# A change to a kernel

A Trainium2 kernel in raw Bass. Each change is traced through the code before it is run; then its result is given, and at the end why.

## The inputs

From the reference program:

~~~python
D_MODEL = 2048
BATCH = 1
SEQ = 512
DEPTH = 2
N_MIXERS = 2
BLOCK = 128
NEG_INF = -1e30
RMS_EPS = 1e-6
FOX_HEAD_DIM = 64
FOX_HEADS = D_MODEL // FOX_HEAD_DIM
FOX_WIDTH = FOX_HEADS * FOX_HEAD_DIM
FOX_IN = 4 * FOX_WIDTH + FOX_HEADS
SWA_HEAD_DIM = 64
SWA_Q_HEADS = D_MODEL // SWA_HEAD_DIM
SWA_KV_HEADS = SWA_Q_HEADS // 8
SWA_GROUP = SWA_Q_HEADS // SWA_KV_HEADS
SWA_WINDOW = 128
SWA_WIDTH = SWA_Q_HEADS * SWA_HEAD_DIM
SWA_KV_WIDTH = SWA_KV_HEADS * SWA_HEAD_DIM
SWA_IN = 2 * SWA_WIDTH + 2 * SWA_KV_WIDTH
ROPE_THETA = 500000.0
ROT_DIM = SWA_HEAD_DIM // 4
N_FOX_LAYERS = (DEPTH + 1) // 2
N_SWA_LAYERS = DEPTH // 2
DEPTH_2 = 1
CHUNK = 64
D_RWKV = D_MODEL // 2
D_HGRN = D_MODEL - D_RWKV
RWKV_HEAD = 64
RWKV_HEADS = D_RWKV // RWKV_HEAD
DECAY_RANK = max(32, int(round(1.8 * D_RWKV ** 0.5 / 32)) * 32)
A_RANK = max(32, int(round(1.8 * D_RWKV ** 0.5 / 32)) * 32)
VRES_RANK = max(32, int(round(1.3 * D_RWKV ** 0.5 / 32)) * 32)
HGRN_EXPAND = 128
def setup_inputs(seed=0):
    out = dict(first_inputs(seed))
    for name, value in second_inputs(seed + 1).items():
        if name != "x":
            out[name + "_2"] = value
    return out
def setup_inputs(seed=0):
    import zlib
    import numpy as np
    out = dict(_drawn_inputs(seed))
    spreads = {}
    factors = {'norm_g': 6.604,
     'swa_sinks': 34.329,
     'final_g': 2.683,
     'w_decay_up_2': 8.0,
     'a0_2': 7.577,
     'a_up_2': 2.82,
     'k_k_2': 45.332,
     'k_a_2': 6.186,
     'ln_x_w_2': 20.57,
     'ln_x_b_2': 47.664,
     'g_norm_w_2': 15.595,
     'ln_b_2': 2.809}
    for name, (base, spread) in spreads.items():
        noise = np.random.default_rng([zlib.crc32(name.encode()), seed]).standard_normal(out[name].shape)
        drawn = base * np.exp(spread * noise) if base else spread * noise
        out[name] = __import__('jax').numpy.asarray(drawn.astype(out[name].dtype))
    for name, factor in factors.items():
        out[name] = (out[name] * factor).astype(out[name].dtype)
    return out
~~~

## The kernel

This version passes the check below. Parts that the changes do not touch are left out, as marked.

~~~python
from contextlib import ExitStack
import numpy as np
import concourse.bass as bass
from concourse import mybir
F32 = mybir.dt.float32
BF16 = mybir.dt.bfloat16
U8 = mybir.dt.uint8
ALU = mybir.AluOpType
ACT = mybir.ActivationFunctionType
AX_X = mybir.AxisListType.X
P = 128
D = 2048
SEQ = 512
# ... lines 14 to 18 left out
GH = N // HD
# ... lines 20 to 22 left out
CH = 128
NCH = SEQ // CH
# ... lines 25 to 39 left out
def at(i, rate, k):
    return k if i is None else i * rate + k
def build(nc, a, out):
    with ExitStack() as ctx:
# ... lines 44 to 63 left out
        class Carve:
            def __init__(self, region, at_=0):
                self.region, self.at = region, at_
            def __call__(self, *shape, dt=F32):
                n = int(np.prod(shape))
                words = n if dt == F32 else (n * 2 + 3) // 4
                v = self.region[:, self.at:self.at + words]
                self.at += words
                assert self.at <= self.region.shape[1], self.at
# ... lines 73 to 83 left out
        taken = [sem("taken0"), sem("taken1")]
# ... lines 85 to 93 left out
        def barrier(name, eng):
            phases[name] += 1
            eng.drain().then_inc(phase_end[name], 1)
            for other, s in phase_end.items():
                if other != name:
                    eng.wait_ge(s, phases[name])
        class Steps:
            def __init__(self, eng, s):
                self.eng, self.s, self.base, self.n, self.i, self.rate = eng, s, 0, 0, None, 0
            def __call__(self, ins):
                self.n += 1
                ins.then_inc(self.s, 1)
                self.eng.wait_ge(self.s, at(self.i, self.rate, self.base + self.n))
            def enter(self, i, rate):
                self.base += self.n
                self.n, self.i, self.rate = 0, i, rate
            def leave(self, rounds):
                assert self.n == self.rate, f"steps per round: {self.n}, not {self.rate}"
                self.base, self.n, self.i = self.base + rounds * self.rate, 0, None
        class Gemm:
            def __init__(self, tally, i=None, jrate=0, urate=0):
                self.t, self.i, self.jr, self.ur, self.u = tally, i, jrate, urate, 0
# ... lines 116 to 122 stand in the diff
                return banks[n % 2], taken[n % 2]
            def product(self, eng, j):
                eng.wait_ge(gemm_done, at(self.i, self.jr, self.t.jobs + j + 1))
# ... lines 126 to 132 stand in the diff
        class Turns:
            def __init__(self, tally, i=None, rate=0):
                self.t, self.i, self.rate, self.n = tally, i, rate, 0
            def claim(self, eng):
                n = self.n
                self.n += 1
                eng.wait_ge(tr_out[n % 2], at(self.i, self.rate // 2, self.t.turns // 2 + n // 2))
                return banks[6 + n % 2]
            def wait(self, eng, n):
                eng.wait_ge(tr_done, at(self.i, self.rate, self.t.turns + n + 1))
                return banks[6 + n % 2], tr_out[n % 2]
            def wait_out(self, eng, n):
                eng.wait_ge(tr_out[n % 2], at(self.i, self.rate // 2, self.t.turns // 2 + n // 2 + 1))
# ... lines 146 to 148 left out
        class Slots:
            def __init__(self, i=None, rate=0):
                self.i, self.rate, self.n = i, rate, 0
            def wait(self, pe, s):
                k = PE_T.slots + s
                pe.wait_ge(w_full[k % SLOTS], at(self.i, 16 * self.rate // SLOTS, 16 * (k // SLOTS + 1)))
# ... lines 155 to 192 left out
        masks = ws[:, nm.at:nm.at + MASKS * P].bitcast(mybir.dt.int32)
# ... lines 194 to 225 left out
        def norm_out_t(eng, tr, t, dst, par):
            for q in range(4):
                turn = 4 * t + q
                if turn % 2 == par:
                    bank, out_sem = tr.wait(eng, turn)
                    to = chan(dst)[:, 4 * q:4 * q + 4, t * P:(t + 1) * P]
                    frm = bank[:].rearrange("p (k s) -> p k s", k=4)
                    (eng.activation(to, frm, ACT.Copy) if par == 0 else eng.tensor_copy(to, frm)).then_inc(out_sem, 1)
        def norm_out(eng, n, dst, par, tally):
            tr = Turns(tally)
            for t in range(TT):
                norm_out_t(eng, tr, t, dst, par)
# ... lines 238 to 321 left out
        UNITS = GH * TT
        s_done = {m: sem(f"scores_done_{m}") for m in ("fox", "swa")}
        max_ready = {m: sem(f"max_ready_{m}") for m in ("fox", "swa")}
        probs = {m: sem(f"probs_ready_{m}") for m in ("fox", "swa")}
        av_done = {m: sem(f"av_done_{m}") for m in ("fox", "swa")}
        y_ready = {m: sem(f"y_ready_{m}") for m in ("fox", "swa")}
# ... lines 328 to 333 left out
        nmax, rsum, den, rden = ac(UNITS), ac(UNITS), ac(UNITS), ac(UNITS)
        both = ac.at
        kt_, vt, c3g, ones3 = ac(4, N), ac(TT, N), ac(GH, N, dt=BF16), ac(P, dt=BF16)
        ac.at = both
# ... lines 338 to 340 left out
        sinkb, sk8, nsk8, nmax2, esink = ac(FOX_HEADS), ac(GH), ac(GH), ac(UNITS), ac(UNITS)
# ... lines 342 to 346 left out
        TR = {"fox": UNITS + 4, "swa": UNITS + 10}
        def attn_pe(pe, m, ht):
            with pe.Fori(0, GROUPS) as i:
# ... lines 350 to 368 left out
                        mm.then_inc(tr_done, 1)
                    pe.wait_ge(q_in, i + 1)
                    for ct in range(4):
                        bank = tr.claim(pe)
                        for t in range(TT):
                            mm = pe.transpose(bank[:, t * P:(t + 1) * P], qtok[:, t, ct * P:(ct + 1) * P], ident[:])
                        mm.then_inc(tr_done, 1)
                    for n in (4, 5):
                        tr.wait_out(pe, n)
                def scores(u):
# ... lines 379 to 385 stand in the diff
                        pe.matmul(bank[:, 0:nk], ones3, c3g[:, h, 0:nk], start=False, stop=False)
                    wide = P if m == "fox" or b == 0 else 2 * P
# ... lines 388 to 394 stand in the diff
                    mm.then_inc(tr_done, 1)
                obank = {}
                def values(u):
                    h, b = divmod(u, TT)
                    k0, nk = keys(m, b)
                    if b == 0:
                        obank[h] = g.claim(pe)
                    tr.wait_out(pe, T0[m] + u)
                    for kb in range(nk // P):
                        v = vt[:, k0 // P + kb, h * HD:(h + 1) * HD] if m == "fox" else kvtok[:, k0 // P + kb, HD:2 * HD]
                        mm = pe.matmul(obank[h][:, b * HD:(b + 1) * HD], probt[:, u % 2, kb * P:(kb + 1) * P], v,
                                       start=(kb == 0), stop=(kb == nk // P - 1))
                    mm.then_inc(av_done[m], 1)
                for n in range(UNITS + 3):
                    if n < UNITS:
                        scores(n)
                    if 2 <= n < UNITS + 2:
# ... lines 412 to 418 stand in the diff
                        mm = pe.transpose(bank[:, ct * P:(ct + 1) * P], yt[:, t, ct * P:(ct + 1) * P], ident[:])
                    mm.then_inc(tr_done, 1)
                assert g.u == JR[m][1] and tr.n == TR[m]
            g.close(GROUPS, *JR[m]), sl.close(GROUPS), tr.close(TR[m], GROUPS)
# ... lines 423 to 429 stand in the diff
                else:
                    eng.activation(probt[:, u % 2, 0:nk], bank[:, 0:nk], ACT.Copy).then_inc(out_sem, 1)
        def y_out(eng, i, m, tr, dst):
            for t in range(TT):
                if t % 2 == (eng is nc.vector):
                    bank, out_sem = tr.wait(eng, T0[m] + UNITS + t)
                    to = chan(dst)[:, bass.ds(i * 4, 4), t * P:(t + 1) * P]
                    frm = bank[:].rearrange("p (k s) -> p k s", k=4)
                    (eng.tensor_copy(to, frm) if eng is nc.vector else
                     eng.activation(to, frm, ACT.Copy)).then_inc(out_sem, 1)
        def attn_act(act, st, m, dst):
            with act.Fori(0, GROUPS) as i:
# ... lines 442 to 445 left out
                        bank, out_sem = g.product(act, ct)
                        st(act.activation(qz[0:HD, ct, 0, :], bank[0:HD, :], ACT.Copy, scale=0.125))
                        act.activation(qz[HD:P, ct, 1, :], bank[HD:P, :], ACT.Copy, scale=0.125).then_inc(out_sem, 1)
                    for t in range(TT):
                        bank, out_sem = g.product(act, 8 + t)
                        act.activation(vt[:, t, :], bank[:], ACT.Copy).then_inc(out_sem, 1)
                else:
                    for t in range(TT):
                        bank, out_sem = g.product(act, t)
                        act.activation(kvtok[:, t, :], bank[:, 0:P], ACT.Copy).then_inc(out_sem, 1)
# ... lines 456 to 462 stand in the diff
                if m == "swa":
                    bank, out_sem = tr.wait(act, 0)
                    act.activation(kt2[:, 0:2 * P], bank[:, 0:2 * P], ACT.Copy).then_inc(out_sem, 1)
                    for ct in (0, 2):
                        bank, out_sem = tr.wait(act, 2 + ct)
                        st(act.activation(qz[0:HD, ct, 0, :], bank[0:HD, :], ACT.Copy))
                        act.activation(qz[HD:P, ct, 1, :], bank[HD:P, :], ACT.Copy).then_inc(out_sem, 1)
                for n in range(UNITS + 2):
                    if n < UNITS:
                        h, b = divmod(n, TT)
                        nk = keys(m, b)[1]
                        act.wait_ge(max_ready[m], i * UNITS + n + 1)
                        act.wait_ge(tr_done, at(i, TR[m], ACT_T.turns + (T0[m] + n - 2 if n >= 3 else 0)))
                        act.activation(prob[:, n % 3, 0:nk], banks[2 + n % 4][:, 0:nk], ACT.Exp,
                                       bias=(nmax if m == "fox" else nmax2)[:, n:n + 1],
                                       accum_out=rsum[:, n:n + 1]).then_inc(probs[m], 1)
# ... lines 479 to 486 left out
        def attn_dve(dve, st, m, dst):
# ... lines 488 to 491 left out
            with dve.Fori(0, GROUPS) as i:
# ... lines 493 to 519 left out
                        g.wait_taken(dve, j)
                    rope(qtok.rearrange("p t (h d) -> p t h d", h=GH), GH).then_inc(q_in, 1)
                for t in range(TT):
                    bank, out_sem = g.product(dve, JR[m][0] - 4 + t)
                    dve.wait_ge(sig_in[m], i * 4 + t + 1)
                    dve.tensor_tensor(gate[:, t, :], bank[:], gate[:, t, :], ALU.mult).then_inc(out_sem, 1)
                if m == "swa":
                    bank, out_sem = tr.wait(dve, 1)
                    dve.tensor_copy(kt2[:, 2 * P:4 * P], bank[:, 0:2 * P]).then_inc(out_sem, 1)
                    for ct in (1, 3):
                        bank, out_sem = tr.wait(dve, 2 + ct)
# ... lines 531 to 538 stand in the diff
                        st(dve.tensor_tensor(den[:, c], rsum[:, c], esink[:, c], ALU.add))
                    st(dve.reciprocal(rden[:, c], (den if m == "swa" else rsum)[:, c]))
                    bank, out_sem = g.bank(JR[m][0] + h)
                    dve.tensor_tensor(yt[:, :, h * HD:(h + 1) * HD],
                                      bank[:, 0:TT * HD].rearrange("p (t d) -> p t d", t=TT),
                                      rden[:, c].unsqueeze(2).broadcast_to([P, TT, HD]), ALU.mult).then_inc(out_sem, 1)
                for n in range(UNITS + 5):
                    if n < UNITS:
                        h, b = divmod(n, TT)
                        nk = keys(m, b)[1]
                        dve.wait_ge(s_done[m], i * UNITS + n + 1)
# ... lines 550 to 556 left out
                    if 2 <= n < UNITS + 2:
                        attn_turn_out(dve, i, m, tr, n - 2)
                    if n >= 8 and n % 4 == 0:
                        head_out(n // 4 - 2)
                for j in (GH - 2, GH - 1):
                    g.wait_taken(dve, JR[m][0] + j)
                dve.tensor_tensor(yt, yt, gate, ALU.mult).then_inc(y_ready[m], 1)
                y_out(dve, i, m, tr, dst)
            st.leave(GROUPS)
            g.close(GROUPS, *JR[m]), tr.close(TR[m], GROUPS)
        def attn_pool(pool, st, m):
            if m == "fox":
# ... lines 569 to 575 stand in the diff
                pool.dma_start(cos_, a["cos"]).then_inc(rope_in, 16)
# ... lines 577 to 583 stand in the diff
        NH = HALF // HD
        wa_ready, sh_ready = sem("wa_ready"), sem("shifted")
        rw_in, sq_ready, cc_ready = sem("rw_params_in"), sem("kk_squared"), sem("decay_sums_ready")
        ea_in_ready, exps_ready, ea_ready = sem("decay_before_ready"), sem("exps_ready"), sem("decay_before_exp")
        bk_ready, bz_ready, rkr_ready = sem("b_and_k_ready"), sem("bz_and_kz_ready"), sem("rkr_ready")
        zsig, prep_done, round_done = sem("z_sigmoid"), sem("prep_done"), sem("rwkv_round_done")
        ch_done, ch_act, ch_dve = sem("chunk_products"), sem("chunk_out_act"), sem("chunk_out_dve")
        o_sq, o_root, o_ready = sem("o_var_ready"), sem("o_root"), sem("o_ready")
        vsh_ready = sem("v_shifted")
        rc_ = Carve(ws)
        kz, vtm, btm, ktm = rc_(CT, 2, SEQ), rc_(TT, HALF), rc_(TT, HALF), rc_(TT, HALF)
# ... lines 595 to 601 left out
        omka, gexp, bonus = rc_(CT), rc_(CT, NCH), rc_(TT, NH)
        osum, ovar, oroot, orstd = rc_(TT * NH), rc_(TT * NH), rc_(TT * NH), rc_(TT * NH)
        wa_mu = rc_(1)
        shared_at = rc_.at
        lw, cs_, cc, ep, em, ea, asg, kk, sq = [rc_(SEQ) for _ in range(9)]
        rc_.at = shared_at
# ... lines 608 to 610 left out
        rc_.at = shared_at
        w_wa = rc_(KT, P)
        rc2 = Carve(r2, 8 * SEQ)
        ar, bz = rc2(CT, NCH, 2, P), rc2(CT, 2, SEQ)
# ... lines 615 to 627 left out
        def keep_where(dve, to, mask, frm):
            dve.sem_inc(held, 1)
# ... lines 630 to 647 left out
            act.activation(wa[0:RANK, :], wa[0:RANK, :], ACT.Tanh).then_inc(wa_ready, 1)
        ROUNDS = RW // HALF
        RJ, RT_ = (16, 16), 8
        CHUNK = [(f"G{h}", 2 + h % 2, "dve") for h in range(NH)] + [("L", 4, "dve")]
        for lv in range(1, LEVELS):
            CHUNK += [(f"W{lv}", 5, "act")] + [(f"X{lv}", 2, "dve")] * (lv < LEVELS - 1) + [(f"T{lv}", 3, "dve")]
        CHUNK += [("R", 4, "act"), ("U", 5, "dve"), ("O", 2, "act"), ("S", 3, "dve")]
        CN = {"pe": len(CHUNK), "act": sum(e == "act" for *_, e in CHUNK), "dve": sum(e == "dve" for *_, e in CHUNK)}
        CBANK = {name: banks[b] for name, b, _ in CHUNK}
        def ch_count(who, name):
            upto = [x for x, *_ in CHUNK].index(name) + 1
# ... lines 659 to 665 stand in the diff
            with pe.Fori(0, ROUNDS) as i:
                g, tr, sl = Gemm(PE_T, i, *RJ), Turns(PE_T, i, RT_), Slots(i, 8)
# ... lines 668 to 674 stand in the diff
                        mm = pe.transpose(bank[:, t * P:(t + 1) * P], vsh[:, ct, t * P:(t + 1) * P], ident[:])
                    mm.then_inc(tr_done, 1)
                for ct in range(CT):
                    for w in range(2):
                        bank = g.claim(pe)
                        pe.matmul(bank[:], up[:, w, ct * P:(ct + 1) * P], wa, start=True, stop=True).then_inc(gemm_done, 1)
                    pe.wait_ge(sq_ready, i * 2 + ct + 1)
                    bank = g.claim(pe)
                    pe.matmul(bank[:], bones, sq, start=True, stop=True).then_inc(gemm_done, 1)
                    pe.wait_ge(bk_ready, i * 4 + 2 * ct + 2)
                    for x in (bt, kt2_):
                        bank = tr.claim(pe)
                        for t in range(TT):
                            mm = pe.transpose(bank[:, t * P:(t + 1) * P], x[:, t * P:(t + 1) * P], ident[:])
                        mm.then_inc(tr_done, 1)
                    pe.wait_ge(rkr_ready, i * 2 + ct + 1)
                    bank = g.claim(pe)
                    for t in range(TT):
                        mm = pe.matmul(bank[:, 2 * t:2 * t + 2], sq[:, t * P:(t + 1) * P], bones2, start=True, stop=True)
# ... lines 694 to 700 stand in the diff
                        mm = pe.matmul(CBANK[name][:, h * P:(h + 1) * P], lhs[:, h, 0:P], rhs[:, h, :], start=True, stop=True)
                    mm.then_inc(ch_done, 1)
                for c in range(NCH):
                    tk = slice(c * P, (c + 1) * P)
                    ch_wait(pe, "act", i, c, None)
                    ch_wait(pe, "dve", i, c, None)
                    for h in range(NH):
                        if h >= 2:
                            ch_wait(pe, "dve", i, c, f"G{h - 2}")
                        bank = CBANK[f"G{h}"]
                        both_ = ar[:, h // 2, c, :, :].rearrange("p x t -> p (x t)")
                        pe.matmul(bank[:, 0:2 * P], bz[:, h // 2, h % 2, tk], both_, start=True, stop=True)
                        pe.matmul(bank[:, 2 * P:4 * P], kz[:, h // 2, h % 2, tk], both_, start=True,
                                  stop=True).then_inc(ch_done, 1)
# ... lines 715 to 717 left out
                    mm.then_inc(ch_done, 1)
# ... lines 719 to 730 left out
                    mm.then_inc(ch_done, 1)
# ... lines 732 to 736 left out
                    mm.then_inc(ch_done, 1)
# ... lines 738 to 745 left out
                    mm.then_inc(ch_done, 1)
# ... lines 747 to 750 left out
                    mm.then_inc(ch_done, 1)
# ... lines 752 to 754 left out
                    for t in range(TT):
                        mm = pe.transpose(bank[:, t * P:(t + 1) * P], o_tm[:, t, ct * P:(ct + 1) * P], ident[:])
                    mm.then_inc(tr_done, 1)
                assert (g.u, tr.n) == (RJ[1], RT_), (g.u, tr.n)
            g.close(ROUNDS, *RJ), sl.close(ROUNDS), tr.close(RT_, ROUNDS)
        def tok_out(eng, tr, n, to):
            bank, out_sem = tr.wait(eng, n)
            frm = bank[:].rearrange("p (t c) -> p t c", t=TT)
            (eng.tensor_copy(to, frm) if eng is nc.vector else eng.activation(to, frm, ACT.Copy)).then_inc(out_sem, 1)
        def rwkv_act(act, st, dst):
# ... lines 765 to 785 stand in the diff
                    act.activation(asg, bank[:], ACT.Sigmoid, bias=par[:, ct, A0:A0 + 1]).then_inc(out_sem, 1)
                    bank, out_sem = g.product(act, 10 + 4 * ct)
                    act.activation(ep, bank[:], ACT.Sqrt).then_inc(out_sem, 1)
                    act.wait_ge(cc_ready, i * 4 + 2 * ct + 2)
                    act.activation(em, cc, ACT.Exp, scale=-1.0).then_inc(exps_ready, 1)
                    act.activation(gexp[:, ct, :], gexp[:, ct, :], ACT.Exp).then_inc(exps_ready, 1)
                    act.wait_ge(ea_in_ready, i * 2 + ct + 1)
                    act.activation(ea, ea, ACT.Exp).then_inc(exps_ready, 1)
                    act.wait_ge(rkr_ready, i * 2 + ct + 1)
                    act.activation(ep, cc, ACT.Exp).then_inc(exps_ready, 1)
# ... lines 796 to 802 left out
                for c in range(NCH):
                    for lv in range(1, LEVELS):
                        ch_wait(act, "pe", i, c, f"W{lv}")
                        act.activation(wsb.rearrange("p h n -> p (h n)"), CBANK[f"W{lv}"][:], ACT.Copy).then_inc(ch_act, 1)
                    ch_wait(act, "pe", i, c, "R")
                    act.activation(r0s, CBANK["R"][:, 0:HALF], ACT.Copy).then_inc(ch_act, 1)
                    ch_wait(act, "pe", i, c, "O")
                    act.activation(o_tm[:, c, :], CBANK["O"][:, 0:HALF], ACT.Copy).then_inc(ch_act, 1)
# ... lines 811 to 817 left out
        def rwkv_dve(dve, st, dst):
            dve.wait_ge(bones_in, 64)
            for z in (bz, kz):
                st(dve.memset(z[0:HD, :, 1, :], 0.0))
                st(dve.memset(z[HD:P, :, 0, :], 0.0))
            with dve.Fori(0, ROUNDS) as i:
                g, tr = Gemm(DVE_T, i, *RJ), Turns(DVE_T, i, RT_)
                st.enter(i, 67)
                dve.wait_ge(rw_in, i * 64 + 64)
                to = [rsh, rsh, ksh, ksh, vsh, vsh, sz, sz]
                for j in range(8):
# ... lines 829 to 835 stand in the diff
                st(dve.tensor_tensor(sz.rearrange("p c s -> p (c s)"), sz.rearrange("p c s -> p (c s)"),
                                     o_tm.rearrange("p t n -> p (t n)"), ALU.mult))
                tok_out(dve, tr, 1, vtm[:, :, P:2 * P])
                st(dve.tensor_scalar(omka, par[:, :, K_A], -1.0, 1.0, ALU.mult, ALU.add))
                for ct in range(CT):
                    pc = [par[:, ct, x:x + 1] for x in range(10)]
                    g.wait_taken(dve, 8 + 4 * ct)
                    st(dve.tensor_scalar(lw, cs_, -EXP_HALF, None, ALU.mult))
                    st(dve.tensor_tensor_scan(cs_, reset, lw, 0.0, ALU.mult, ALU.add))
                    c3v = cs_.rearrange("p (c t) -> p c t", c=NCH)
                    ccv = cc.rearrange("p (c t) -> p c t", c=NCH)
                    mid = CH // 2 - 1
                    dve.tensor_tensor(ccv, c3v, c3v[:, :, mid:mid + 1].broadcast_to([P, NCH, CH]),
                                      ALU.subtract).then_inc(cc_ready, 1)
                    dve.wait_ge(cc_ready, i * 4 + 2 * ct + 1)
                    st(dve.tensor_copy(gexp[:, ct, NCH - 1:NCH], cc[:, SEQ - 1:SEQ]))
                    dve.tensor_tensor(gexp[:, ct, 0:NCH - 1], ccv[:, 0:NCH - 1, CH - 1], c3v[:, 1:NCH, mid],
# ... lines 853 to 855 left out
                    if ct:
                        dve.wait_ge(gemm_done, at(i, RJ[0], DVE_T.jobs + 12))
# ... lines 858 to 866 left out
                    dve.sem_inc(rkr_ready, 1)
                    dve.wait_ge(exps_ready, i * 8 + 4 * ct + 4)
                    kkv, eav = kk.rearrange("p (c t) -> p c t", c=NCH), ea.rearrange("p (c t) -> p c t", c=NCH)
                    st(dve.scalar_tensor_tensor(ar[:, ct, :, 0, :], kkv, -1.0, eav, ALU.mult, ALU.mult))
                    st(dve.tensor_tensor(ar[:, ct, :, 1, :], rsh[:, ct, :].rearrange("p (c t) -> p c t", c=NCH),
                                         ep.rearrange("p (c t) -> p c t", c=NCH), ALU.mult))
                    st(dve.tensor_tensor(kk, kk, asg, ALU.mult))
                    if ct:
                        dve.wait_ge(bz_ready, i * 8 + 4)
                        dve.wait_ge(tr_done, at(i, RT_, DVE_T.turns + 4))
# ... lines 877 to 883 left out
                    dve.sem_inc(prep_done, 1)
                st(dve.memset(m4, 0.0))
                st(dve.memset(stbd, 0.0))
                dve.sem_inc(prep_done, 1)
                idb = ident[:].unsqueeze(1).broadcast_to([P, NH, P])
                for c in range(NCH):
# ... lines 890 to 895 left out
                    for h in range(NH):
                        ch_wait(dve, "pe", i, c, f"G{h}")
                        keep_where(dve, m4[:, h, :], tril4[:], CBANK[f"G{h}"][:]).then_inc(ch_dve, 1)
# ... lines 899 to 901 left out
                    merge(xx, lmask[:, 0, :], "L").then_inc(ch_dve, 1)
                    for lv in range(1, LEVELS):
                        if lv < LEVELS - 1:
                            ch_wait(dve, "pe", i, c, f"X{lv}")
                            merge(xx, lmask[:, lv, :], f"X{lv}").then_inc(ch_dve, 1)
                        ch_wait(dve, "pe", i, c, f"T{lv}")
                        merge(xt, lmaskt[:, lv, :], f"T{lv}").then_inc(ch_dve, 1)
                    ch_wait(dve, "pe", i, c, "U")
                    dve.tensor_copy(us, CBANK["U"][:, 0:HALF]).then_inc(ch_dve, 1)
# ... lines 911 to 913 left out
                    dve.scalar_tensor_tensor(stbd[:, 1, :], stmp[:, 1, :], gexp[:, 1, c:c + 1], bmask,
                                             ALU.mult, ALU.mult).then_inc(ch_dve, 1)
                ch_wait(dve, "act", i, NCH - 1, "S")
# ... lines 917 to 922 left out
                ch_wait(dve, "pe", i, NCH - 1, "S")
# ... lines 924 to 930 left out
                st(dve.tensor_tensor(tmp, vtm.rearrange("p t (h d) -> p (t h) d", h=NH),
                                     bonus.rearrange("p t h -> p (t h)").unsqueeze(2).broadcast_to(sh), ALU.mult))
                dve.tensor_tensor(o3, o3, tmp, ALU.add).then_inc(o_ready, 1)
                bank, out_sem = tr.wait(dve, 7)
                o_t = chan(dst)[:, bass.ds(i * CT, CT), :]
                dve.tensor_copy(chan(dst)[:, bass.ds(i * CT + 1, 1), :].rearrange("p o s -> p (o s)"), bank[:]).then_inc(out_sem, 1)
                tr.wait_out(dve, 6)
                tr.wait_out(dve, 7)
                dve.tensor_tensor(o_t, o_t, sz, ALU.mult).then_inc(round_done, 1)
            st.leave(ROUNDS)
# ... lines 941 to 947 stand in the diff
                pool.dma_start(up, row("rw_up").rearrange("o p c n -> p (o c) n")).then_inc(rw_in, 16)
                pool.dma_start(gnw, row("gn_w").broadcast_to([P, HALF])).then_inc(rw_in, 16)
                pool.dma_start(gnb, row("gn_b").broadcast_to([P, HALF])).then_inc(rw_in, 16)
        HJ, HT = (10, 10), 4
        hp_in, h_sig, h_qs = sem("hgrn_params_in"), sem("h_sigmoid"), sem("h_q_ready")
        h_lf, h_ln, h_b, h_exp, h_dif = sem("h_log_in"), sem("h_log_out"), sem("h_sums"), sem("h_exps"), sem("h_level_in")
        h_lexp, h_mix, h_att, h_att_out = sem("h_level_exp"), sem("h_mix_ready"), sem("h_att_done"), sem("h_att_out")
        h_kd, h_prod, h_o, h_s = sem("h_kd_ready"), sem("h_products"), sem("h_o_out"), sem("h_state_out")
        h_sq, h_root, h_ready, h_done, h_begin = (sem("h_sq_ready"), sem("h_root"), sem("h_ready"), sem("hgrn_round_done"),
                                                  sem("h_zeroed"))
# ... lines 958 to 960 left out
        mix = [hc(CT, SEQ) for _ in range(2)]
        att = hc(CT, NCH, CH)
        hs_ = hc(CT, P)
        hgl = hc(CT, NCH)
        hpar, lbc = hc(CT, 2), hc(CT, 8)
        hss, hroot, hrstd = hc(TT * CT), hc(TT * CT), hc(TT * CT)
        hreset = hc(SEQ)
        LB, OML, LLB, L1M = 4, 5, 6, 7
        def flat(x):
            return x.rearrange("p c s -> p (c s)")
# ... lines 971 to 977 stand in the diff
                g, tr, sl = Gemm(PE_T, i, *HJ), Turns(PE_T, i, HT), Slots(i, 8)
                weights(pe, g, sl, chan(ht), HALF, by_channel=True)
                weights(pe, g, sl, chan(ht), HALF, by_channel=True)
                weights(pe, g, sl, chan(ht), HALF, by_channel=False)
                weights(pe, g, sl, chan(ht), HALF, by_channel=True)
                pe.wait_ge(h_begin, i + 1)
# ... lines 984 to 990 stand in the diff
                            pe.wait_ge(h_qs, i * 2 + 2)
                        for c in range(NCH):
                            tk = slice(c * P, (c + 1) * P)
                            lhs, rhs = (mix[lv % 2], mix[lv % 2]) if lv < LEVELS else (hk, qs)
                            mm = pe.matmul(banks[2 + n % 2][:, tk], lhs[:, ct, tk], rhs[:, ct, tk], start=True, stop=True)
                        mm.then_inc(h_att, 1)
                pe.wait_ge(h_kd, i * 2 + 2)
                for ct in range(CT):
                    bank = tr.claim(pe)
# ... lines 1000 to 1013 stand in the diff
                        mm = pe.matmul(banks[4][:, cs], att[:, ct, c, :], itm[:, c, cs], start=False, stop=True)
                    mm.then_inc(h_prod, 1)
                    for ct in range(CT):
                        cs = slice(ct * P, (ct + 1) * P)
                        mm = pe.matmul(banks[5][:, cs], kdtm[:, c, cs], itm[:, c, cs], start=True, stop=True)
                    mm.then_inc(h_prod, 1)
                pe.wait_ge(h_ready, i + 1)
                for ct in range(CT):
                    bank = tr.claim(pe)
                    for t in range(TT):
                        mm = pe.transpose(bank[:, t * P:(t + 1) * P], ho[:, t, ct * P:(ct + 1) * P], ident[:])
                    mm.then_inc(tr_done, 1)
                assert (g.u, tr.n) == (HJ[1], HT)
            g.close(ROUNDS, *HJ), sl.close(ROUNDS), tr.close(HT, ROUNDS)
        def hgrn_act(act, st, dst):
# ... lines 1029 to 1035 stand in the diff
                for ct in range(CT):
                    bank, out_sem = g.product(act, 2 + ct)
                    st(act.activation(hk[:, ct, :], bank[:], ACT.Sigmoid, scale=-1.0))
                    act.activation(hf[:, ct, :], bank[:], ACT.Copy).then_inc(out_sem, 1)
                for t in range(TT):
                    bank, out_sem = g.product(act, 4 + t)
                    act.activation(itm[:, t, :], bank[:, 0:HALF], ACT.Copy).then_inc(out_sem, 1)
                act.wait_ge(h_lf, i * 6 + 1)
                act.activation(lbc[:, :, 1], lbc[:, :, 0], ACT.Exp).then_inc(h_ln, 1)
                act.wait_ge(h_lf, i * 6 + 3)
                act.activation(lbc[:, :, LLB], lbc[:, :, LLB], ACT.Ln).then_inc(h_ln, 1)
# ... lines 1047 to 1064 left out
                for c in range(NCH):
                    act.wait_ge(h_prod, i * 8 + 2 * c + 1)
                    act.activation(ho[:, c, :], banks[4][:, 0:HALF], ACT.Copy).then_inc(h_o, 1)
# ... lines 1068 to 1074 left out
        def hgrn_dve(dve, st, dst):
            st(dve.memset(flat(att.rearrange("p c n t -> p c (n t)")), 0.0))
            with dve.Fori(0, ROUNDS) as i:
# ... lines 1078 to 1110 left out
                dve.sem_inc(h_lf, 1)
# ... lines 1112 to 1118 left out
                dve.tensor_tensor(flat(kd).rearrange("p (n t) -> p n t", t=CH), b8[:, :, CH - 1:CH].broadcast_to(
                    [P, CT * NCH, CH]), b8, ALU.subtract).then_inc(h_b, 1)
# ... lines 1121 to 1138 left out
                def level_out(lv):
                    for ct in range(CT):
                        n = CT * lv + ct
                        dve.wait_ge(h_att, i * 16 + n + 1)
                        keep_where(dve, att[:, ct, :, :], lmaskt[:, lv, :].unsqueeze(1).broadcast_to([P, NCH, CH]),
                                            banks[2 + n % 2][:].rearrange("p (n t) -> p n t", n=NCH)).then_inc(h_att_out, 1)
# ... lines 1145 to 1158 left out
                dve.tensor_tensor(flat(kd), flat(kd), flat(hk), ALU.mult).then_inc(h_kd, 1)
                dve.sem_inc(h_kd, 1)
                for ct in range(CT):
                    bank, out_sem = g.bank(8 + ct)
                    dve.wait_ge(h_sig, i * 4 + 2 + ct + 1)
                    dve.scalar_tensor_tensor(hz[:, ct, :], hf[:, ct, :], hpar[:, ct, 1:2], bank[:],
                                             ALU.mult, ALU.mult).then_inc(out_sem, 1)
                tok_out(dve, tr, 1, kdtm[:, :, P:2 * P])
                for c in range(NCH):
                    dve.wait_ge(h_prod, i * 8 + 2 * c + 2)
                    for ct in range(CT):
# ... lines 1170 to 1176 stand in the diff
                dve.tensor_reduce(hss, m3, AX_X, ALU.add).then_inc(h_sq, 1)
                dve.wait_ge(h_root, i + 1)
                st(dve.reciprocal(hrstd, hroot))
                dve.tensor_tensor(h3, h3, hrstd.unsqueeze(2).broadcast_to([P, TT * CT, P]), ALU.mult).then_inc(h_ready, 1)
                bank, out_sem = tr.wait(dve, 3)
                o_t = chan(dst)[:, bass.ds(i * CT + 8, CT), :]
                dve.tensor_copy(chan(dst)[:, bass.ds(i * CT + 9, 1), :].rearrange("p o s -> p (o s)"), bank[:]).then_inc(out_sem, 1)
                tr.wait_out(dve, 2)
                tr.wait_out(dve, 3)
                for j in (8, 9):
                    g.wait_taken(dve, j)
                dve.tensor_tensor(o_t, o_t, hz, ALU.mult).then_inc(h_done, 1)
# ... lines 1189 to 1208 left out
            for t in range(TT):
                st(dve.tensor_scalar(s[:, t, :], s[:, t, :], mv[:, t, 0:1], lrstd[:, t:t + 1], ALU.subtract, ALU.mult))
                st(dve.tensor_tensor(s[:, t, :], s[:, t, :], ln_w, ALU.mult))
                dve.tensor_tensor(s[:, t, :], s[:, t, :], ln_b, ALU.add).then_inc(ln_ready, 1)
        def ln_act(act):
            act.wait_ge(ln_var, TT)
            act.activation(lroot, mv[:, :, 1], ACT.Sqrt, bias=eps[LN_EPS]).then_inc(ln_root, 1)
        block = ctx.enter_context(nc.Block())
        @block.sync
        def _(sp):
# ... lines 1219 to 1224 stand in the diff
                for s in range(SLOTS):
                    sp.wait_ge(w_free, i * SLOTS + (s - 6))
                    sp.dma_start(wring[:, s, :], a["w"][bass.ds(i * SLOTS + s, 1)].rearrange("o p n -> p (o n)")
                                 ).then_inc(w_full[s], 16)
            for t in range(TT):
                sp.wait_ge(ln_ready, t + 1)
                sp.dma_start(out[t * P:(t + 1) * P, :], tok(r1)[:, t, :]).then_inc(ln_out, 16)
            sp.wait_ge(ln_out, 16 * TT)
        CONSTS = 5 * 16
        @block.tensor
# ... lines 1235 to 1380 left out
~~~

## The check

Each version is built for the chip and then run in the instruction-level simulator with its race detector on. The run must end, and the outputs must be finite and agree with the reference within bounds. A version can fail by a data race, a semaphore race, a deadlock, NaN or inf, wrong values, a read of memory that it has not written, or a refusal by the build. The simulator fills memory that was never written with NaN and refuses most reads of bytes that still belong to an earlier tile. The race detector takes semaphore waits and drains, with what follows from them, as order. Queue order serves between TensorE's matmuls and transposes, except in the row-tile case below; on another engine it does not order a compute instruction's write after an earlier compute instruction's read, whatever the distance. It also counts as data races, when nothing orders them, two engines on one PSUM bank and 32-partition quadrant, reads included; two matmuls from different row tiles of one tiling mode into one bank and quadrant; and two Pool instructions in which different Q7 cores both read or both write the same 16 partitions, the cores being counted from each operand's start partition. A wait on an engine's compute instruction covers its earlier compute instructions. Most reads of SBUF or PSUM bytes last written under another tensor's name are refused, padding included.

## Change 1, to the kernel above

~~~diff
--- before.py
+++ after.py
@@ -116,7 +116,7 @@
             def claim(self, eng):
                 n = self.t.uses + self.u
                 self.u += 1
-                eng.wait_ge(taken[n % 2], at(self.i, self.ur // 2, n // 2))
+                eng.wait_ge(taken[n % 2], 1 + at(self.i, self.ur // 2, n // 2))
                 return banks[n % 2]
             def bank(self, u):
                 n = self.t.uses + u
@@ -126,7 +126,7 @@
                 return self.bank(j)
             def wait_taken(self, eng, u):
                 n = self.t.uses + u
-                eng.wait_ge(taken[n % 2], at(self.i, self.ur // 2, n // 2 + 1))
+                eng.wait_ge(taken[n % 2], 1 + at(self.i, self.ur // 2, n // 2 + 1))
             def close(self, rounds, jobs, uses):
                 self.t.jobs += jobs * rounds
                 self.t.uses += uses * rounds
@@ -379,7 +379,7 @@
                     h, b = divmod(u, TT)
                     k0, nk = keys(m, b)
                     bank = banks[2 + u % 4]
-                    pe.wait_ge(probs[m], i * UNITS + max(0, u - 3))
+                    pe.wait_ge(probs[m], 1 + i * UNITS + max(0, u - 3))
                     kv = kt_[:, h // 2, k0:k0 + nk] if m == "fox" else kt2[:, k0:k0 + nk]
                     pe.matmul(bank[:, 0:nk], qz[:, h // 2, h % 2, b * P:(b + 1) * P], kv, start=True, stop=False)
                     if m == "fox":
@@ -388,7 +388,7 @@
                     pe.matmul(bank[:, nk - wide:nk], identb[:], maskb[:, 2 * P - wide:2 * P],
                               start=False, stop=True).then_inc(s_done[m], 1)
                 def turn(u):
-                    pe.wait_ge(probs[m], i * UNITS + u + 1)
+                    pe.wait_ge(probs[m], 1 + i * UNITS + u + 1)
                     bank = tr.claim(pe)
                     for kb in range(keys(m, u % TT)[1] // P):
                         mm = pe.transpose(bank[:, kb * P:(kb + 1) * P], prob[:, u % 3, kb * P:(kb + 1) * P], ident[:])
@@ -412,7 +412,7 @@
                         turn(n - 2)
                     if n >= 3:
                         values(n - 3)
-                pe.wait_ge(y_ready[m], i + 1)
+                pe.wait_ge(y_ready[m], 1 + i + 1)
                 for t in range(TT):
                     bank = tr.claim(pe)
                     for ct in range(4):
@@ -423,7 +423,7 @@
         def attn_turn_out(eng, i, m, tr, u):
             if u % 2 == (eng is nc.vector):
                 bank, out_sem = tr.wait(eng, T0[m] + u)
-                eng.wait_ge(av_done[m], i * UNITS + max(0, u - 1))
+                eng.wait_ge(av_done[m], 1 + i * UNITS + max(0, u - 1))
                 nk = keys(m, u % TT)[1]
                 if eng is nc.vector:
                     eng.tensor_copy(probt[:, u % 2, 0:nk], bank[:, 0:nk]).then_inc(out_sem, 1)
@@ -456,7 +456,7 @@
                     for t in range(TT):
                         bank, out_sem = g.product(act, 4 + t)
                         act.activation(qtok[:, t, :], bank[:], ACT.Copy, scale=0.125).then_inc(out_sem, 1)
-                act.wait_ge(y_ready[m], i)
+                act.wait_ge(y_ready[m], 1 + i)
                 for t in range(TT):
                     bank, _ = g.product(act, JR[m][0] - 4 + t)
                     act.activation(gate[:, t, :], bank[:], ACT.Sigmoid).then_inc(sig_in[m], 1)
@@ -531,8 +531,8 @@
                         st(dve.tensor_copy(qz[0:HD, ct, 0, :], bank[0:HD, :]))
                         dve.tensor_copy(qz[HD:P, ct, 1, :], bank[HD:P, :]).then_inc(out_sem, 1)
                 def head_out(h):
-                    dve.wait_ge(av_done[m], i * UNITS + 4 * h + 4)
-                    dve.wait_ge(probs[m], i * UNITS + 4 * h + 4)
+                    dve.wait_ge(av_done[m], 1 + i * UNITS + 4 * h + 4)
+                    dve.wait_ge(probs[m], 1 + i * UNITS + 4 * h + 4)
                     c = slice(4 * h, 4 * h + 4)
                     if m == "swa":
                         dve.wait_ge(sinks_exp, i * GH + h + 1)
@@ -569,7 +569,7 @@
                 st(pool.memset(ones3, 1.0))
                 st(pool.memset(c3g, 0.0))
                 with pool.Fori(0, GROUPS) as i:
-                    pool.wait_ge(probs[m], i * UNITS)
+                    pool.wait_ge(probs[m], 1 + i * UNITS)
                     pool.dma_start(c3g[0:3, :, :], a["c3"][:, bass.ds(i * (GH * SEQ), GH * SEQ)].rearrange(
                         "c (h s) -> c h s", h=GH)).then_inc(c3_in, 16)
             else:
@@ -577,7 +577,7 @@
                 pool.dma_start(sin_, a["sin"]).then_inc(rope_in, 16)
                 pool.dma_start(sinkb, a["sinks"].broadcast_to([P, FOX_HEADS])).then_inc(rope_in, 16)
                 with pool.Fori(0, GROUPS) as i:
-                    pool.wait_ge(probs[m], i * UNITS)
+                    pool.wait_ge(probs[m], 1 + i * UNITS)
                     pool.dma_start(w_kv, a["w_kv"][bass.ds(i, 1)].rearrange("o p k n -> p (o k) n")
                                    ).then_inc(wkv_in, 16)
         CT = HALF // P
@@ -659,7 +659,7 @@
             return sum(who in ("pe", e) for _, _, e in CHUNK[:upto])
         def ch_wait(eng, who, i, c, name):
             s = {"pe": ch_done, "act": ch_act, "dve": ch_dve}[who]
-            eng.wait_ge(s, at(i, NCH * CN[who], c * CN[who] + (ch_count(who, name) if name else 0)))
+            eng.wait_ge(s, 1 + at(i, NCH * CN[who], c * CN[who] + (ch_count(who, name) if name else 0)))
         def rwkv_pe(pe, ht):
             pe.wait_ge(bones_in, 64)
             pe.wait_ge(wa_ready, 2)
@@ -668,7 +668,7 @@
                 for _ in range(4):
                     weights(pe, g, sl, chan(ht), HALF, by_channel=True)
                 pe.wait_ge(rw_in, i * 64 + 64)
-                pe.wait_ge(vsh_ready, i * 2 + 2)
+                pe.wait_ge(vsh_ready, 1 + i * 2 + 2)
                 for ct in range(CT):
                     bank = tr.claim(pe)
                     for t in range(TT):
@@ -694,7 +694,7 @@
                     mm.then_inc(gemm_done, 1)
                 for n in (4, 5):
                     tr.wait_out(pe, n)
-                pe.wait_ge(prep_done, i * 3 + 3)
+                pe.wait_ge(prep_done, 1 + i * 3 + 3)
                 pe.wait_ge(bz_ready, i * 8 + 8)
                 def four(name, lhs, rhs):
                     for h in range(NH):
@@ -765,21 +765,21 @@
             with act.Fori(0, ROUNDS) as i:
                 g, tr = Gemm(ACT_T, i, *RJ), Turns(ACT_T, i, RT_)
                 st.enter(i, 0)
-                act.wait_ge(round_done, i)
+                act.wait_ge(round_done, 1 + i)
                 for j in range(8):
                     bank, out_sem = g.product(act, j)
-                    act.wait_ge(sh_ready, i * 6 + (0 if j < 2 else j - 1 if j < 5 else 4 if j == 5 else j - 3))
-                    act.wait_ge(vsh_ready, i * 2 + (0 if j < 6 else j - 5))
+                    act.wait_ge(sh_ready, 1 + i * 6 + (0 if j < 2 else j - 1 if j < 5 else 4 if j == 5 else j - 3))
+                    act.wait_ge(vsh_ready, 1 + i * 2 + (0 if j < 6 else j - 5))
                     act.activation(raw[j % 2][:, 1:SEQ + 1], bank[:], ACT.Copy).then_inc(out_sem, 1)
                     if j == 5:
                         tok_out(act, tr, 0, vtm[:, :, 0:P]) if False else None
-                act.wait_ge(sh_ready, i * 6 + 6)
+                act.wait_ge(sh_ready, 1 + i * 6 + 6)
                 act.activation(o_tm.rearrange("p t n -> p (t n)"), sz.rearrange("p c s -> p (c s)"),
                                ACT.Sigmoid).then_inc(zsig, 1)
                 act.wait_ge(rw_in, i * 64 + 64)
                 tok_out(act, tr, 0, vtm[:, :, 0:P])
                 for ct in range(CT):
-                    act.wait_ge(prep_done, i * 3 + ct)
+                    act.wait_ge(prep_done, 1 + i * 3 + ct)
                     bank, out_sem = g.product(act, 8 + 4 * ct)
                     act.activation(cs_, bank[:], ACT.Sigmoid, bias=par[:, ct, W0:W0 + 1]).then_inc(out_sem, 1)
                     bank, out_sem = g.product(act, 9 + 4 * ct)
@@ -829,7 +829,7 @@
                     g.wait_taken(dve, j)
                     if j:
                         dve.wait_ge(vsh_ready if 5 <= j <= 6 else sh_ready,
-                                    i * 2 + j - 4 if 5 <= j <= 6 else i * 6 + (j if j < 5 else j - 2))
+                                    1 + (i * 2 + j - 4 if 5 <= j <= 6 else i * 6 + (j if j < 5 else j - 2)))
                     shift(dve, st, raw[j % 2], par[:, j % 2, j // 2:j // 2 + 1], to[j][:, j % 2, :]).then_inc(
                         vsh_ready if j // 2 == 2 else sh_ready, 1)
                 dve.wait_ge(zsig, i + 1)
@@ -941,7 +941,7 @@
             g.close(ROUNDS, *RJ), tr.close(RT_, ROUNDS)
         def rwkv_pool(pool):
             with pool.Fori(0, ROUNDS) as i:
-                pool.wait_ge(round_done, i)
+                pool.wait_ge(round_done, 1 + i)
                 def row(name):
                     return a[name][bass.ds(i, 1)]
                 pool.dma_start(par, row("rw_par").rearrange("o p c n -> p (o c) n")).then_inc(rw_in, 16)
@@ -971,7 +971,7 @@
         def hgrn_pool(pool):
             pool.dma_start(hreset, a["reset"]).then_inc(hp_in, 16)
             with pool.Fori(0, ROUNDS) as i:
-                pool.wait_ge(h_done, i)
+                pool.wait_ge(h_done, 1 + i)
                 pool.dma_start(hpar, a["hg_par"][bass.ds(i, 1)].rearrange("o p c n -> p (o c) n")).then_inc(hp_in, 16)
         def hgrn_pe(pe, ht):
             with pe.Fori(0, ROUNDS) as i:
@@ -984,7 +984,7 @@
                 for lv in range(LEVELS + 1):
                     for ct in range(CT):
                         n = CT * lv + ct
-                        pe.wait_ge(h_att_out, i * 16 + max(0, n - 1))
+                        pe.wait_ge(h_att_out, 1 + i * 16 + max(0, n - 1))
                         if lv < LEVELS:
                             pe.wait_ge(h_mix, i * 14 + 2 * lv + 2)
                         else:
@@ -1000,14 +1000,14 @@
                     for t in range(TT):
                         mm = pe.transpose(bank[:, t * P:(t + 1) * P], kd[:, ct, t * P:(t + 1) * P], ident[:])
                     mm.then_inc(tr_done, 1)
-                pe.wait_ge(h_att_out, i * 16 + 16)
+                pe.wait_ge(h_att_out, 1 + i * 16 + 16)
                 for j in (6, 7):
                     g.wait_taken(pe, j)
                 for n in range(2):
                     tr.wait_out(pe, n)
                 for c in range(NCH):
-                    pe.wait_ge(h_s, i * NCH + c)
-                    pe.wait_ge(h_o, i * NCH + c)
+                    pe.wait_ge(h_s, 1 + i * NCH + c)
+                    pe.wait_ge(h_o, 1 + i * NCH + c)
                     for ct in range(CT):
                         cs = slice(ct * P, (ct + 1) * P)
                         pe.matmul(banks[4][:, cs], qe[:, ct, c * P:(c + 1) * P], hs_[:, ct, :], start=True, stop=False)
@@ -1029,7 +1029,7 @@
             with act.Fori(0, ROUNDS) as i:
                 g, tr = Gemm(ACT_T, i, *HJ), Turns(ACT_T, i, HT)
                 st.enter(i, 4)
-                act.wait_ge(h_done, i)
+                act.wait_ge(h_done, 1 + i)
                 for ct in range(CT):
                     bank, _ = g.product(act, ct)
                     act.activation(qs[:, ct, :], bank[:], ACT.Sigmoid).then_inc(h_sig, 1)
@@ -1170,7 +1170,7 @@
                         ins = dve.scalar_tensor_tensor(hs_[:, ct, :], hs_[:, ct, :], hgl[:, ct, c:c + 1],
                                                        banks[5][:, ct * P:(ct + 1) * P], ALU.mult, ALU.add)
                         ins.then_inc(h_s, 1) if ct else st(ins)
-                dve.wait_ge(h_o, i * NCH + NCH)
+                dve.wait_ge(h_o, 1 + i * NCH + NCH)
                 h3 = ho.rearrange("p t (h d) -> p (t h) d", h=CT)
                 m3 = flat(mix[0]).rearrange("p (x d) -> p x d", d=P)
                 st(dve.tensor_tensor(m3, h3, h3, ALU.mult))
@@ -1219,6 +1219,9 @@
             for to, frm in ((ident[:], "ident"), (identb[:], "identb"), (maskb[:], "maskb"), (masks, "masks"),
                             (small[:, 12:16], "eps")):
                 sp.dma_start(to, a[frm]).then_inc(consts_in, 16)
+            for s in [*taken, *probs.values(), *y_ready.values(), *av_done.values(), sh_ready, vsh_ready, prep_done,
+                      round_done, h_done, h_att_out, h_s, h_o, ch_done, ch_act, ch_dve]:
+                sp.sem_inc(s, 1)
             for s in range(SLOTS):
                 sp.dma_start(wring[:, s, :], a["w"][s]).then_inc(w_full[s], 16)
             with sp.Fori(1, ALL_SLOTS // SLOTS) as i:
~~~

### Trace

1. The hunks, in the diff's order.
- `Gemm.claim` and `Gemm.wait_taken`: threshold on `taken[0]`, `taken[1]` raised by 1.
- Attention on PE: `probs[m]` (in `scores` and `turn`) and `y_ready[m]` raised by 1.
- `attn_turn_out`: `av_done[m]`. `attn_act`: `y_ready[m]`. `head_out`: `av_done[m]`, `probs[m]`. `attn_pool`: `probs[m]` in both branches.
- `ch_wait`: `ch_done`, `ch_act`, `ch_dve`. `rwkv_pe`: `vsh_ready`, `prep_done`.
- `rwkv_act`: `round_done`, `sh_ready` twice, `vsh_ready`, `prep_done`. `rwkv_dve`: `vsh_ready` or `sh_ready`. `rwkv_pool`: `round_done`.
- HGRN: `h_done` on Pool and ACT, `h_att_out` twice, `h_s`, and `h_o` on PE and DVE.
- SP: one `sp.sem_inc(s, 1)` per semaphore, in a list, after the constant DMAs and before the weight DMAs.
No buffer, bank, shape or instruction operand changes.

2. Names in the SP list. `taken` is a list of two. `probs`, `y_ready` and `av_done` are dicts over fox and swa, so `.values()` gives two each. `sh_ready`, `vsh_ready`, `prep_done`, `round_done`, `ch_done`, `ch_act`, `ch_dve`, `h_done`, `h_att_out`, `h_s` and `h_o` are all assigned in `build` before `@block.sync`. The total is 8 + 11 = 19 increments. Every semaphore raised in step 1 is in the list once, and the list holds none that step 1 lacks. Loop variable `s` is rebound by the next `for s in range(SLOTS)`. `sem_inc` with a count is already used as `dve.sem_inc(held, 1)`.

3. Can SP be held before the increments? The printed lines ahead of them are plain `sp.dma_start` calls. The added increments themselves wait for nothing, and the first wait printed after them is `w_free` in the Fori. No cycle passes through SP here.

4. Is the SP increment always the first on its semaphore? If an engine's own increment could come first, a wait for 1 would be met by either. `taken`: n = 0 waits `taken[0] >= 1`, n = 1 waits `taken[1] >= 1`, n = 2 waits `taken[0] >= 2`. A consumer increments `out_sem` only after `gemm_done`, from a matmul behind the claim. So SP comes first, and n = 2 needs SP plus the first release, which is the old meaning. Later phases start from `t.uses`, and the constant 1 is outside `at`, so it is added once whatever the round. With `i` None, `at` gives k and the sum is k + 1.

5. `probs[m]`: for u = 0 to 3 in round 0 PE waits for 1. ACT's first exp waits `max_ready`, which follows `s_done` from `scores(0)`, itself behind the wait for 1. SP is first. `turn(0)` needs 2: SP plus exp 0. `scores(4)` needs 1 + 1, again exp 0. `head_out(0)` needs 5: SP plus four exps. At i = 1, u = 0, the threshold is 1 + UNITS, all exps of round 0. Pool's wait for 1 at i = 0 is met by SP's increment even if exps follow, since they are ordered behind it.

6. `av_done[m]`: the first waits are for u = 0 on ACT and u = 1 on DVE, both for 1. Could PE's `values(0)` increment meet DVE's wait in place of SP's? `values(0)` waits `tr.wait_out(pe, T0[m] + u)`, hence ACT's copy of u = 0, which itself waited for 1. SP's increment is before PE's, so the count of 1 is always SP's. For u = 2 the need is 2, that is `values(0)`, which frees `probt` slot 0.

7. `y_ready[m]`: ACT waits for 1 at i = 0. DVE increments after `sig_in[m]`, which ACT raises behind that wait. PE needs 2, SP plus DVE. At i = 1 ACT needs 2, so the overwrite of `gate` stays behind the previous multiply.

8. `sh_ready` and `vsh_ready`: at j = 0 ACT waits for 1 on both. DVE's shift 0 waits `g.wait_taken(dve, 0)`, released by ACT's copy after those waits. So SP leads on both. ACT j = 2 needs `sh_ready` 2, shift 0 done before `raw[0]` is rewritten. DVE j = 1 needs 2; j = 5 needs `vsh_ready` 1 + 1 = 2; j = 6 needs 3; j = 7 needs `sh_ready` 6, which is SP plus shifts 0 to 3 and 6 at most five: 1 + 5. Shifts counted there are 0, 1, 2, 3 and 6, five of them. The brackets in `1 + (... if ... else ...)` put the 1 on both arms. PE's `vsh_ready` 3 means both shifts.

9. `prep_done` and `round_done`: ACT waits `prep_done` 1 at ct = 0, before the exps for which DVE waits at `exps_ready` before its own increment. PE needs 4: SP plus three. `round_done`: ACT and Pool both wait for 1; DVE's increment at the end of round 0 needs `rw_in` from Pool and products from ACT, so both waits come first.

10. `ch_done` needs closer care, since PE does not wait for it at 1 before PE increments it. PE at c = 0 waits `ch_act` >= 1 and `ch_dve` >= 1 through `name` None. The list order is `ch_done, ch_act, ch_dve`, so SP has already raised `ch_done` when it raises `ch_act`, and here a wait on SP's later `sem_inc` covers its earlier one. PE's G0 increment is therefore after SP's. DVE's wait for G0 needs 2. ACT's and DVE's own increments follow PE's products. At c = 1 every threshold is 1 + CN[who] plus its position, unchanged in meaning.

11. HGRN: `h_att_out` is waited for at 1 by PE for n = 0 and 1 before `h_att` lets DVE's `level_out` increment. n = 2 needs 2, the last 17 in round 0: SP plus 16. `h_s` and `h_o` at c = 0 are waited for at 1 ahead of the first `h_prod`, which gates both producers. DVE's `h_o` needs 5, SP plus four copies. `h_done`: Pool and ACT wait for 1; DVE's end of round needs ACT's results and Pool's parameters (the wait on `hp_in` is in lines left out).

12. Is any wait on these semaphores left at its old value? Printed waits on them all appear in the diff or go through `claim`, `wait_taken` or `ch_wait`. Waits printed without a shift are on `tr_done`, `tr_out`, `gemm_done`, `bz_ready`, `exps_ready`, `cc_ready`, `sig_in`, `h_mix`, `h_prod` and the like, none of which SP raises. Lines 550 to 556, 811 to 817, 890 to 895, 1047 to 1064 and others are left out; a direct wait there cannot be excluded, nor is one shown.

13. Operand form: `1 + i * UNITS` puts the int on the left of a loop expression, where the printed code had it on the right. The Trainium skill does not say how the builder treats this; it is ordinary arithmetic on an expression.

14. Weighing. The shift is uniform, each semaphore gets one SP credit, and that credit precedes every other increment by the chains in steps 4 to 11. The riskiest new access is SP's increment of `ch_done` against PE's, closed by `ch_wait(pe, "act", i, c, None)` together with the list order. What remains is an unseen unshifted wait, or the left-hand int. The forecast is that the check is passed.

Verdict before the run: it passes the check (chance of passing: 82 in 100).

### Result

The version passed the check.

## Why change 1 passed

A near version failed with a semaphore race:

~~~text
SemaphoreRace: DVE (I-5516) waits for semaphore $111 taken0 >= 1, which can be met by SP (I-57) (incremented it to 1) and also by DVE (I-5514) (incremented it to 2): on hardware the wait may pass after either.
~~~

From that version to this one:

~~~diff
--- before.py
+++ after.py
@@ -117,5 +117,5 @@
                 n = self.t.uses + self.u
                 self.u += 1
-                eng.wait_ge(taken[n % 2], at(self.i, self.ur // 2, n // 2))
+                eng.wait_ge(taken[n % 2], 1 + at(self.i, self.ur // 2, n // 2))
                 return banks[n % 2]
             def bank(self, u):
@@ -127,5 +127,5 @@
             def wait_taken(self, eng, u):
                 n = self.t.uses + u
-                eng.wait_ge(taken[n % 2], at(self.i, self.ur // 2, n // 2 + 1))
+                eng.wait_ge(taken[n % 2], 1 + at(self.i, self.ur // 2, n // 2 + 1))
             def close(self, rounds, jobs, uses):
                 self.t.jobs += jobs * rounds
~~~

Each raised semaphore gets one `sp.sem_inc(s, 1)`, so two things must hold: every threshold counts the extra unit, and SP's increment is ordered before any engine increment that a wait does not count, unless that increment is ordered after the wait. The place where the near version broke is `taken`, whose thresholds are computed in two separate methods.

`claim` now waits `1 + at(self.i, self.ur // 2, n // 2)`. The first use of each bank waits for 1, which only SP can supply, because any release follows PE work issued behind that claim. `wait_taken` waits `1 + at(self.i, self.ur // 2, n // 2 + 1)`: for n = 0 that is 2, SP's unit plus the release.

The near version lacked both `1 +` terms. Its claim for n = 0 waited for 0, so the claim itself did not tie PE to SP's increment, and its `wait_taken` for n = 0 waited for 1, which SP's unit alone could meet before the release. The message shows that: a DVE wait `taken0 >= 1` could be met by SP (I-57) or by DVE (I-5514). The call site is not named; among the printed uses on DVE, `wait_taken` fits. The unshifted claim would also let n = 3 take a bank on SP's unit alone.

The deciding rule, that a wait which either of two increments may meet is a semaphore race, comes from the message; it holds where the increment that the wait did not count is ordered neither after the wait nor after the one it counted.

On a chip. No chip run of this version is shown, and a pass in the simulator leaves that open.

The trace in hindsight. Step 4 decided it: it counts the thresholds of `claim` on `taken[0]` and `taken[1]` from SP's unit upward. It does not work out those of `wait_taken`, which step 1 lists as raised and which fits the near version's message. One clause there is false: "A consumer increments `out_sem` only after `gemm_done`". `head_out` takes `g.bank(JR[m][0] + h)` and waits `av_done` and `probs`, not `gemm_done`. The conclusion survives, since `values` increments `av_done` behind `obank[h] = g.claim(pe)`.

These numbers recount correctly: 8 + 11 = 19 increments, `sh_ready` 6 at j = 7, `h_att_out` 17. Step 12 and the `hp_in` clause of step 11 rest on left-out lines. The pass settles, for the simulator, step 12's doubt about unseen unshifted waits and step 13's about the int on the left. Step 14 ranked `ch_done` riskiest; the near run shows `taken` as one real break point.

To carry over. When a change adds a starting increment to semaphores, check that every wait, including those inside helper methods, is raised by the same amount, and that the new unit is ordered before any ordinary increment that a wait does not count, unless that increment is ordered after the wait. Ordering the unit before all of each semaphore's ordinary increments is enough, by a wait on it or, where the unit is a `sem_inc` as for `ch_done`, by a wait on a later `sem_inc` of the same engine.
